# A change to a kernel

A Trainium2 kernel in raw Bass for eight cores. Each change is traced through the code before it is run; then its result is given, and at the end why.

## The inputs

From the reference program:

~~~python
D_MODEL = 2048
BATCH = 4
SEQ = 2048
DEPTH = 1
CHUNK = 64
D_CONV = D_MODEL // 2
CONV_K = 3
D_POOL = D_MODEL // 2
POOL_WINDOWS = (2, 4, 8, 16)
N_POOL_GROUPS = len(POOL_WINDOWS)
POOL_GROUP_W = D_POOL // N_POOL_GROUPS
POOL_GROUP_OUT = D_MODEL // N_POOL_GROUPS
D_FF = ((8 * D_MODEL // 3 + 255) // 256) * 256
D_IN = 3 * D_CONV + D_POOL + 2 * D_MODEL
EPS = 1e-6
kernel_name = "hybrid_shortconv_multipool_gated_block"
def setup_inputs(seed: int = 0) -> dict:
    key = jax.random.key(seed)
    ks = jax.random.split(key, 16)
    f32 = jnp.float32
    L = DEPTH
    nrm = lambda k, shape, fan_in: jax.random.normal(k, shape, f32) * (fan_in ** -0.5)
    return {
        "x": jax.random.normal(ks[0], (BATCH, SEQ, D_MODEL), f32),
        "norm1_g": 1.0 + 0.02 * jax.random.normal(ks[1], (L, D_MODEL), f32),
        "w_in": nrm(ks[2], (L, D_MODEL, D_IN), D_MODEL),
        "b_gate": 0.01 * jax.random.normal(ks[3], (L, 2 * D_MODEL), f32),
        "conv_w": nrm(ks[4], (L, CONV_K, D_CONV), CONV_K),
        "conv_b": 0.01 * jax.random.normal(ks[5], (L, D_CONV), f32),
        "w_a_out": nrm(ks[6], (L, D_CONV, D_MODEL), D_CONV),
        "w_pool": nrm(ks[7], (L, N_POOL_GROUPS, POOL_GROUP_W, POOL_GROUP_OUT), POOL_GROUP_W),
        "pool_scale": 1.0 + 0.02 * jax.random.normal(ks[8], (L, D_MODEL), f32),
        "w_o": nrm(ks[9], (L, D_MODEL, D_MODEL), D_MODEL),
        "norm2_g": 1.0 + 0.02 * jax.random.normal(ks[10], (L, D_MODEL), f32),
        "w_ffn_gate": nrm(ks[11], (L, D_MODEL, D_FF), D_MODEL),
        "w_ffn_up": nrm(ks[12], (L, D_MODEL, D_FF), D_MODEL),
        "w_ffn_down": nrm(ks[13], (L, D_FF, D_MODEL), D_FF),
        "final_g": 1.0 + 0.02 * jax.random.normal(ks[14], (D_MODEL,), f32),
    }
~~~

## The kernel

This version passes the check below. Parts that the changes do not touch are left out, as marked.

~~~python
from contextlib import ExitStack
import numpy as np
import concourse.bass as bass
import concourse.mybir as mybir
from concourse.bass_utils import run_bass_kernel_spmd
F32 = mybir.dt.float32
BF16 = mybir.dt.bfloat16
I32 = mybir.dt.int32
AF = mybir.ActivationFunctionType
ALU = mybir.AluOpType
NCORES = 8
D = 2048
# ... lines 13 to 16 left out
NB = 16
# ... lines 18 to 26 left out
XT = NB * 512
# ... lines 28 to 150 left out
    place, before, held, taken = {}, {}, {}, 0
# ... lines 152 to 168 left out
def sum_plan():
# ... lines 170 to 175 left out
    for n, g in GROUPS:
# ... lines 177 to 181 left out
        last = g == len(groups_of(n)) - 1
        nxt = last and n + 1 in STRASSEN and n + 1 != N_FF0 + NPL
# ... lines 184 to 221 left out
    def up(self, *key):
        self.n += self.step
        self.counts[key] = self.n
        return self.step
    def at(self, *key):
        return self.counts.get(key, self.step)
# ... lines 228 to 231 left out
def build(counts):
# ... lines 233 to 242 left out
    with ExitStack() as es:
# ... lines 244 to 255 left out
        ps = es.enter_context(nc.psum_tensor("ps", [128, 4096], F32))
# ... lines 257 to 259 left out
        VD = signal("vector_done")
        AD = signal("scalar_done")
# ... lines 262 to 265 left out
        LX = [signal("x_landed%d" % i, 16) for i in range(8)]
        LX1 = [signal("residual_landed%d" % i, 16) for i in range(16)]
        LW = [signal("weights_landed%d" % i, 16) for i in range(4)]
        LQ = [[signal("unit%d_part_landed%d" % (n, i), 16) for i in range(4)] for n in range(2)]
# ... lines 270 to 287 left out
        xsv = fa(64.25, 2 * XT).rearrange("p (h b t) -> p h b t", h=2, b=NB)
# ... lines 289 to 296 left out
        xsg = [ba(32, 8192).rearrange("p (b t) -> p b t", t=512), ba(136.5, 8192).rearrange("p (b t) -> p b t", t=512)]
# ... lines 298 to 314 left out
        G1, G2, GF = 80, 96, 112
        def PW(c):
            return prm[:, c:c + 1]
# ... lines 318 to 337 left out
        def actv(slot, op):
            return ba(120 + 7 * slot + AO[op], 512)
        def kq(b, h):
            return ("1" if b < 8 else "2") + str(h + 1)
        def xpiece(h, b):
            return (h * NB + b) // 4
        def first_norm_on_gpsimd(h, b):
            return b % 4 == 3 and h * NB + b != 15
        ring = [("sc1", h, b) for h, b in [(0, b) for b in range(NB)] + [(1, b) for b in range(NB)]
                if first_norm_on_gpsimd(h, b)]
        SQ2 = []
        for j in range(9):
            SQ2 += [(0, j + 7), (1, j + 7), (1, j - 1)] if j else []
            SQ2 += [(0, j)] if j < 8 else []
        SQ2 = [k for k in SQ2 if k not in ((0, 0), (1, 8))]
        ring += [("sq2", h, b) for h, b in SQ2]
        ring += [("sc2", h, b) for h in (1, 0) for b in range(3, NB, 4)]
        TE = {k: i % 2 for i, k in enumerate(ring)}
        TE_BEFORE = {k: ring[i - 2] if i > 1 else None for i, k in enumerate(ring)}
        SQB = [tE[0], tE[1], tS[0], tS[1], tD[0], tD[1]]
        ONES_LAST = (1, 3)
        def sqb(h, b):
            return SQB[((NB - 1) * h + b - 1) % 6]
        def te_free(act, *key):
            was = TE_BEFORE[key]
            if was is None:
                return
            if was == ("sq2", 1, 7):
                sig = MM
            else:
                sig = GD
            act.wait_ge(sig.h, sig.at(*was))
        def last_dn(c):
            n = max(i for i, u in enumerate(UNITS) if u[:2] == ("dn", c))
            return "p", n, 1, 3
        def chunk_of_pair(p):
            return max(c for c in range(NCH) if PAIR0[c] <= p)
        def sync_program(sp):
            sp.dma_start(out=xh, in_=x_d[:, 0:XH]).then_inc(LH.h, LH.up("x"))
# ... lines 377 to 384 stand in the diff
            sp.wait_ge(MM.h, MM.at("p", 31, 0, 1))
            load_residual(sp, 0, 0)
            load_residual(sp, 0, 2)
            sp.wait_ge(MM.h, MM.at("p", 31, 0, 2))
            load_residual(sp, 0, 8)
            sp.wait_ge(MM.h, MM.at("p", 31, 0, 5))
            load_residual(sp, 1, 0)
            sp.wait_ge(MM.h, MM.at("p", 31, 0, 4))
            load_residual(sp, 1, 8)
            sp.wait_ge(MM.h, MM.at("p", 32, 0, 7))
            for h, b0 in ((0, 10), (1, 10), (1, 2), (0, 4)):
                load_residual(sp, h, b0)
            sp.wait_ge(MM.h, MM.at("p", 34, 0, 1))
            for h, b0 in ((0, 12), (1, 12), (1, 4), (0, 6)):
                load_residual(sp, h, b0)
            sp.wait_ge(MM.h, MM.at("p", 36, 0, 1))
            for h, b0 in ((0, 14), (1, 14), (1, 6)):
                load_residual(sp, h, b0)
            for h in range(2):
                for b in range(NB):
                    if b in FINAL_GPSIMD[h]:
                        sp.wait_ge(GD.h, GD.at("out", h, b))
                    else:
                        sp.wait_ge(VD.h, VD.at("out", h, b))
                    sp.dma_start(out=out_v[:, h, b, :], in_=x1v[:, h, b, :]).then_inc(OUT.h, OUT.up(h, b))
            sp.wait_ge(OUT.h, OUT.at(1, NB - 1))
        def load_residual(sp, h, b0):
            s = residual_load(h, b0)
            sp.dma_start(out=x1v[:, h, b0:b0 + 2, :], in_=xv4[:, h, b0:b0 + 2, :]).then_inc(s.h, s.up("x"))
        def residual_load(h, b):
            return LX1[(b % 8) // 2 * 4 + (0 if b < 8 else 2) + h]
        LAST_FACTOR = 0
        FINAL_GPSIMD = [{b - 2 for b in range(2, NB) if b % 4 == 1} | {NB - 1}, {b for b in range(NB) if b % 3 == 2}]
        C11_BY = {"cv": AD, "vb": AD, "b": VD, "gate": AD, "wo": VD, "ff": AD, "dn": AD}
        C12_BY = {"cv": VD, "vb": AD, "b": VD, "gate": AD, "wo": VD, "ff": AD, "dn": VD}
        C21_BY = {"cv": VD, "vb": AD, "b": VD, "gate": AD, "wo": VD, "ff": VD, "dn": VD}
        def run(pe, out, lhs, rhs, ks, first=0, last=None):
            ins = None
            for k in ks:
                ins = pe.matmul(out, lhs(k), rhs(k), start=(k == first), stop=(k == last), skip_group_check=True)
# ... lines 425 to 431 left out
        def weights_ready(pe, n, k):
            if n < 2:
                pe.wait_ge(LQ[n][k // 4].h, LQ[n][k // 4].at("x"))
            else:
                pe.wait_ge(LW[wslot(n)].h, LW[wslot(n)].at(n))
        def plain(pe, n, bks, mv, ks, key):
            weights_ready(pe, n, ks[-1])
            for w, B in enumerate(bks):
                ins = run(pe, bank(B), block_weights(n, w), mv, ks, 0, 15)
            ins.then_inc(MM.h, MM.up("pl", n, *key))
# ... lines 442 to 453 left out
        def xmv(h):
            return lambda k: xsg[h][:, k, :]
# ... lines 456 to 492 left out
        def moving_ready(pe, n, mn, last):
# ... lines 494 to 501 left out
            elif n == 32:
                j = 15 if last else 14
# ... lines 504 to 556 left out
        def halo_of(pe, n):
            kind, idx = UNITS[n]
            if kind == "cv":
                B = 6 + idx % 2
# ... lines 561 to 589 left out
            pe.wait_ge(LE[j % 2].h, LE[j % 2].at(j))
            if (j, half) == (0, 0):
                pe.wait_ge(VD.h, VD.at("c12", 15, 0))
                pe.wait_ge(AD.h, AD.at("v1halo", 14, 1))
            elif half == 0:
                pe.wait_ge(VD.h, VD.at("ya", j - 1, 1))
            else:
                pe.wait_ge(VD.h, VD.at("ya", j, 0))
            run(pe, bank(6), lambda k: wa[:, k, :], lambda k: bu[:, k, half * 512:half * 512 + 512], range(8), 0,
                7).then_inc(MM.h, MM.up("ya", j, half))
        def merge_b(pe, j, half):
            g = j // 4
            wp = exb[j % 2][:, 1024:1280].rearrange("p (k c) -> p k c", k=2)
            if half == 0 and j % 4 == 0:
                pe.wait_ge(VD.h, VD.at("pl", 2 * g + 1))
            if (j, half) == (0, 0):
                pe.wait_ge(VD.h, VD.at("halo", 13))
            elif half == 0:
                pe.wait_ge(VD.h, VD.at("yb", j - 1, 1))
            else:
                pe.wait_ge(VD.h, VD.at("yb", j, 0))
            run(pe, bank(7), lambda k: wp[:, k, :],
                lambda k: plv[g // 2][:, 2 * (g % 2) + k, half * 512:half * 512 + 512], range(2), 0, 1).then_inc(
                MM.h, MM.up("yb", j, half))
        def tensor_program(pe):
            pe.wait_ge(VD.h, VD.at("warmz"))
            for _ in range(24):
                pe.matmul(bank(5), warmz[:, 0:128], warmz, start=True, stop=True)
            pe.wait_ge(VD.h, VD.at("fold", 3))
            ones_sum(pe, bank(7)[:, 0:16], sqh[:, 0:16], True, True).then_inc(MM.h, MM.up("hss"))
            for _ in range(28):
                pe.matmul(bank(5), warmz[:, 0:128], warmz, start=True, stop=True)
            for q in range(4):
                pe.wait_ge(VD.h, VD.at("xs", 0, 4 * q + 3))
                plain(pe, 0, (0, 1), xmv(0), range(4 * q, 4 * q + 4), (0, q))
                for b in (4 * q + 1, 4 * q + 3):
                    pe.wait_ge(VD.h, VD.at("sqp", b))
                    ones_sum(pe, bank(6), sqr[b % 5], b == 1, b == NB - 1).then_inc(MM.h, MM.up("ss", 0, b))
            pe.wait_ge(VD.h, VD.at("halo"))
# ... lines 629 to 643 stand in the diff
            halo_rows(pe, 2, 6)
            pe.wait_ge(VD.h, VD.at("se", 1, 0, 2))
            plain(pe, 2, (2, 3), hmv(0), range(16), (0,))
            pe.wait_ge(VD.h, VD.at("se", 0, 1, 2))
            plain(pe, 3, (4, 5), hmv(0), range(16), (0,))
            pe.wait_ge(VD.h, VD.at("sc1", 1, 14))
            pe.wait_ge(GD.h, GD.at("sc1", 1, 15))
            plain(pe, 2, (0, 1), hmv(1), range(16), (1,))
            pe.wait_ge(AD.h, AD.at("vb0", 1, 0))
            plain(pe, 3, (2, 3), hmv(1), range(16), (1,))
            for n in range(4, 16):
                period(pe, n, 0, behind={0: lambda e, n=n: halo_of(e, n)})
            for j in range(16):
                behind = None
                if j:
                    behind = {1: lambda e, j=j: merge_a(e, j - 1, 0), 2: lambda e, j=j: merge_b(e, j - 1, 0),
                              4: lambda e, j=j: merge_a(e, j - 1, 1), 5: lambda e, j=j: merge_b(e, j - 1, 1)}
                period(pe, 16 + j, 0, behind=behind)
            first_output_unit(pe)
            for n in range(33, 40):
                period(pe, n, 0, early=n == 33)
            last_products(pe, 39, 0)
            pe.wait_ge(VD.h, VD.at("c12", 38, 0))
            for k0, k1 in ((0, 7), (8, 15), (7, 8), (15, 16)):
                pe.wait_ge(AD.h, AD.at("xg", k1 - 1))
                plain(pe, 40, (0, 1), xgm, range(k0, k1), (0, k0))
            pe.wait_ge(GD.h, GD.at("sq2", 0, 15))
            ones_sum(pe, bank(6), S2[:, 0, :], True, True).then_inc(MM.h, MM.up("ss2", 0))
            pe.wait_ge(GD.h, GD.at("sq2", 1, 15))
            ones_sum(pe, bank(7), S2[:, 1, :], True, False).then_inc(MM.h, MM.up("ss2", 1))
            pe.wait_ge(AD.h, AD.at("sq2", 1, 7))
            ones_sum(pe, bank(7), tE[TE["sq2", 1, 7]], False, True).then_inc(MM.h, MM.up("sq2", 1, 7))
            pe.wait_ge(VD.h, VD.at("c12", 39, 0))
            plain(pe, 41, (2, 3), xgm, range(16), (0,))
            plain(pe, 42, (4, 5), xgm, range(16), (0,))
            pe.wait_ge(VD.h, VD.at("fu", 0))
            for k0 in range(0, 16, 4):
                pe.wait_ge(VD.h, VD.at("sc2", 1, k0 + 2))
                pe.wait_ge(GD.h, GD.at("sc2", 1, k0 + 3))
                plain(pe, 40, (0, 1), nmv(1), range(k0, k0 + 4), (1, k0))
            pe.wait_ge(VD.h, VD.at("fu", 1))
            plain(pe, 41, (2, 3), nmv(1), range(16), (1,))
            pe.wait_ge(VD.h, VD.at("fu", 2))
            plain(pe, 42, (4, 5), nmv(1), range(16), (1,))
            pe.wait_ge(VD.h, VD.at("act", 0, 1))
            plain(pe, 43, (0, 1), nmv(1), range(16), (1,))
            pe.wait_ge(VD.h, VD.at("sc2", 0, 14))
            pe.wait_ge(GD.h, GD.at("sc2", 0, 15))
            plain(pe, 43, (6, 7), nmv(0), range(12), (0, 0))
            product(pe, 44, 0, 1)
            plain(pe, 43, (6, 7), nmv(0), range(12, 16), (0,))
# ... lines 695 to 758 left out
        def first_norm_sum(v, i):
            if i == 0:
                v.wait_ge(MM.h, MM.at("pl", 1, 0, 3))
                v.wait_ge(GD.h, GD.at("sc1", 1, 7))
                v.wait_ge(VD.h, VD.at("sc1", 1, 6))
            elif i == 1:
                v.wait_ge(GD.h, GD.at("sc1", 1, 15))
                v.wait_ge(VD.h, VD.at("sc1", 1, 14))
                v.wait_ge(VD.h, VD.at("h", 0, 1))
            elif i == 2:
                v.wait_ge(VD.h, VD.at("se", 1, 1, 2))
                v.wait_ge(VD.h, VD.at("h", 1, 1))
            else:
                v.wait_ge(MM.h, MM.at("pl", 3, 1))
                v.wait_ge(VD.h, VD.at("h", 0, 1))
            for k in range(2):
                pair_sums(v, Hv, k, BSPEC[i], ("h", i, k))
# ... lines 776 to 786 left out
        def weight_sum(v, n, i):
            name, a, c, op = ASPEC[i]
            v.wait_ge(LW[wslot(n)].h, LW[wslot(n)].at(n))
            if n >= 16 and i == 2:
                v.wait_ge(VD.h, VD.at("w", n, 0))
            else:
                was = SUM_BEFORE[n, i]
                if was is not None:
                    m = was[0]
                    v.wait_ge(MM.h, MM.at("p", m, len(groups_of(m)) - 1, PROD_OF[ASPEC[was[1]][0]]))
                elif n >= 16:
                    v.wait_ge(MM.h, MM.at("p", 11, 0, 4))
                if i == 1:
                    v.wait_ge(VD.h, VD.at("w", n, 0))
                elif i == 3:
                    v.wait_ge(VD.h, VD.at("w", n, 1))
            v.tensor_tensor(out=weight(n, name), in0=weight(n, a), in1=weight(n, c), op=op).then_inc(
                VD.h, VD.up("w", n, i))
# ... lines 805 to 825 left out
        def conv_tap(v, j, k):
# ... lines 827 to 831 left out
            v.scalar_tensor_tensor(out=R3[s], in0=R2[s][:, 16 - k:1040 - k], scalar=PW((24 + 16 if k == 1 else 32) + j),
# ... lines 833 to 869 left out
        def spare_work(v, n, g, s):
            for what in SUMS[n, g][s]:
                if what[0] == "w":
                    weight_sum(v, what[1], what[2])
# ... lines 874 to 879 left out
                else:
                    first_norm_sum(v, what[1])
# ... lines 882 to 892 left out
        def gated_b(v, j, half):
# ... lines 894 to 900 left out
            v.scalar_tensor_tensor(out=sg, in0=bank(7), scalar=PW(64 + j), in1=sg, op0=ALU.mult,
# ... lines 902 to 1032 left out
            if merge is not None:
                gated_a(v, merge, 0)
            spare_work(v, n, g, 1)
            if prev is not None:
                third_block(v, *prev)
            if merge is not None:
                gated_b(v, merge, 0)
                merged(v, merge, 0)
            spare_work(v, n, g, 2)
            if prev is not None:
                second_block(v, *prev)
            if merge is not None:
                gated_a(v, merge, 1)
            spare_work(v, n, g, 3)
            if merge is not None:
                gated_b(v, merge, 1)
                merged(v, merge, 1)
            first_block(v, n, g)
            spare_work(v, n, g, 4)
        def last_blocks(v, n, g):
            difference(v, n, g)
            fourth_block(v, n, g)
            third_block(v, n, g)
            second_block(v, n, g)
        def scale_for_first(v, h, b):
            v.wait_ge(LX[xpiece(h, b)].h, LX[xpiece(h, b)].at("x"))
            v.tensor_scalar(out=xsg[h][:, b, :], in0=xsv[:, h, b, :], scalar1=PW(G1 + b), scalar2=None,
                            op0=ALU.mult).then_inc(VD.h, VD.up("xs", h, b))
        def first_norm(v, h, b):
            if first_norm_on_gpsimd(h, b):
                return
            v.wait_ge(AD.h, AD.at("r", h))
            v.scalar_tensor_tensor(out=Hv[kq(b, h)][:, b % 8, :], in0=xsv[:, h, b, :], scalar=PW(G1 + b),
                                   in1=bank(6 + h), op0=ALU.mult, op1=ALU.mult).then_inc(VD.h, VD.up("sc1", h, b))
        def second_norm(v, h):
            v.wait_ge(AD.h, AD.at("r2", h))
            for b in range(NB):
                if b % 4 != 3:
                    v.scalar_tensor_tensor(out=Mv[kq(b, h)][:, b % 8, :], in0=x1v[:, h, b, :], scalar=PW(G2 + b),
# ... lines 1072 to 1078 stand in the diff
            if was is not None:
                v.wait_ge(VD.h, VD.at("se", *was, 2))
            for k, B in enumerate((Bc, Bv)):
                v.tensor_tensor(out=tD[k], in0=bank(B), in1=S1[:, half, :], op=ALU.mult).then_inc(
                    VD.h, VD.up("se", s, half, k))
            v.wait_ge(VD.h, VD.at("se", s, half, 1))
            v.tensor_tensor(out=R2e[s][:, 16 + half * 512:528 + half * 512], in0=tD[0], in1=tD[1],
                            op=ALU.mult).then_inc(VD.h, VD.up("se", s, half, 2))
        def first_halo_in(v, s, B, o):
            if s:
                v.wait_ge(VD.h, VD.at("hcv", 0))
            v.wait_ge(MM.h, MM.at("halo", s))
            if s:
                v.wait_ge(AD.h, AD.at("v1halo", 2, 1))
            v.tensor_scalar(out=hc16[:, :], in0=bank(B)[:, o:o + 16], scalar1=1.0, scalar2=None,
                            op0=ALU.mult).then_inc(VD.h, VD.up("hc", s))
            v.wait_ge(VD.h, VD.at("hc", s))
            v.tensor_tensor(out=R2e[s][:, 0:16], in0=bank(B)[:, o + 16:o + 32], in1=hc16[:, :],
                            op=ALU.mult).then_inc(VD.h, VD.up("hcv", s))
        def second_pair(v, q):
            b = 4 * q + 3
            v.wait_ge(AD.h, AD.at("sq", 1, b))
            v.tensor_tensor(out=sqr[b % 5], in0=sqr[b % 5], in1=sqr[(b - 1) % 5], op=ALU.add).then_inc(
                VD.h, VD.up("sqq", b))
        def first_conv_taps(v, s, half):
            o = R3e[s][:, half * 512:half * 512 + 512]
            a, b = 16 + half * 512, 528 + half * 512
            v.wait_ge(AD.h, AD.at("c0", s, half))
            v.scalar_tensor_tensor(out=o, in0=R2e[s][:, a - 2:b - 2], scalar=PW(32 + s), in1=o, op0=ALU.mult,
                                   op1=ALU.add).then_inc(VD.h, VD.up("tap0", s, half, 2))
            v.wait_ge(VD.h, VD.at("tap0", s, half, 2))
            v.scalar_tensor_tensor(out=o, in0=R2e[s][:, a - 1:b - 1], scalar=PW(40 + s), in1=o, op0=ALU.mult,
                                   op1=ALU.add).then_inc(VD.h, VD.up("tap0", s, half, 1))
        def first_bu(v, half, banks):
            v.wait_ge(MM.h, MM.at("pl", 3, half))
            if half == 0:
                v.wait_ge(GD.h, GD.at("sc1", 1, 15))
            for j, B in enumerate(banks):
                v.wait_ge(VD.h, VD.at("tap0", j, half, 1))
                v.tensor_tensor(out=bu[:, j, half * 512:half * 512 + 512], in0=bank(B),
                                in1=R3e[j][:, half * 512:half * 512 + 512], op=ALU.mult).then_inc(
                    VD.h, VD.up("bu", j, half))
        def ff_unnormed(v, f, Bg, Bu, p):
            last = {0: (40, 0, 15), 1: (41, 0), 2: (42, 0)}[f]
            v.wait_ge(MM.h, MM.at("pl", *last))
# ... lines 1124 to 1131 left out
            v.tensor_tensor(out=actv(slot_of(f // 2), "11" if f % 2 == 0 else "21"), in0=tS[p], in1=tD[p],
                            op=ALU.mult).then_inc(VD.h, VD.up("act", f, 0))
        def ff_normed(v, f, h, Bu, p):
            v.wait_ge(AD.h, AD.at("silu", f, h))
            v.tensor_tensor(out=actv(slot_of(f // 2), ("1" if f % 2 == 0 else "2") + str(h + 1)), in0=bank(Bu),
                            in1=tS[p], op=ALU.mult).then_inc(VD.h, VD.up("act", f, h))
        def final_vector(v, h, b):
            if b in FINAL_GPSIMD[h]:
                return
            v.wait_ge(AD.h, AD.at("rf" if h else "SF", h))
            x = x1v[:, h, b, :]
            v.scalar_tensor_tensor(out=x, in0=x, scalar=PW(GF + b), in1=bank(LAST_FACTOR if h else 6), op0=ALU.mult,
                                   op1=ALU.mult).then_inc(VD.h, VD.up("out", h, b))
        def last_residual(v, h, b):
            v.wait_ge(MM.h, MM.at("dl", h, b, KL - 1))
            add_residual(v, h, b, bank(last_banks()[h * NB + b]), ("dl", h, b))
        def vector_program(v):
            v.memset(warmz, 0.0).then_inc(VD.h, VD.up("warmz"))
            v.memset(ones[:, :], 1.0).then_inc(VD.h, VD.up("ones"))
            for i, w in enumerate((128, 64, 32, 16)):
                if i == 0:
                    v.wait_ge(AD.h, AD.at("sqh"))
                else:
                    v.wait_ge(VD.h, VD.at("fold", i - 1))
                v.tensor_tensor(out=sqh[:, 0:w], in0=sqh[:, 0:w], in1=sqh[:, w:2 * w], op=ALU.add).then_inc(
                    VD.h, VD.up("fold", i))
            v.wait_ge(LC.h, LC.at("x"))
            v.tensor_tensor(out=xh3, in0=xh3, in1=prm[:, G1:G1 + 16].unsqueeze(2).to_broadcast([128, 16, 16]),
                            op=ALU.mult).then_inc(VD.h, VD.up("xh"))
            v.wait_ge(VD.h, VD.at("xh"))
            v.wait_ge(AD.h, AD.at("rh"))
            v.tensor_tensor(out=hTh, in0=xh3, in1=rh[:, :].unsqueeze(1).to_broadcast([128, 16, 16]),
                            op=ALU.mult).then_inc(VD.h, VD.up("halo"))
            for q in range(4):
                for b in range(4 * q, 4 * q + 4):
                    scale_for_first(v, 0, b)
                for b in (4 * q + 1, 4 * q + 3):
                    v.wait_ge(AD.h, AD.at("sq", 0, b))
# ... lines 1170 to 1212 stand in the diff
            spare_work(v, 32, 0, 0)
            gated_a(v, 15, 0)
            fourth_block(v, 31, 0)
            spare_work(v, 32, 0, 1)
            gated_b(v, 15, 0)
            merged(v, 15, 0)
            gated_b(v, 15, 1)
            gated_a(v, 15, 1)
            merged(v, 15, 1)
            for i in (1, 3, 2):
                merge_sum(v, 15, i)
            spare_work(v, 32, 0, 2)
            spare_work(v, 32, 0, 3)
            first_block(v, 32, 0)
            spare_work(v, 32, 0, 4)
            for n in range(33, 40):
                group(v, n, 0)
            last_blocks(v, 39, 0)
            second_norm(v, 1)
            ff_unnormed(v, 0, 0, 1, 0)
            ff_unnormed(v, 1, 2, 3, 1)
            ff_unnormed(v, 2, 4, 5, 0)
            second_norm(v, 0)
            ff_normed(v, 0, 1, 1, 0)
            ff_normed(v, 1, 1, 3, 1)
            second_norm_sum(v, 0)
            ff_normed(v, 2, 1, 5, 0)
            second_norm_sum(v, 1)
            for i in range(2):
                weight_sum(v, 44, i)
            ff_normed(v, 3, 1, 1, 1)
            second_norm_sum(v, 3)
            weight_sum(v, 44, 2)
            second_norm_sum(v, 2)
            ff_normed(v, 3, 0, 7, 1)
            weight_sum(v, 44, 3)
            for n, g in GROUPS:
                if n >= 44:
# ... lines 1251 to 1263 left out
        def factor(a, B, S, h, first, key):
            a.wait_ge(MM.h, MM.at(*first))
            a.activation(out=bank(B), in_=bank(B), func=AF.Ln, scale=1.0 / D, bias=EPS).then_inc(
                AD.h, AD.up("ln" + key, h))
            a.wait_ge(AD.h, AD.at("ln" + key, h))
            a.activation(out=S[:, h, :], in_=bank(B), func=AF.Exp, scale=-0.5).then_inc(AD.h, AD.up("S" + key, h))
            a.wait_ge(AD.h, AD.at("S" + key, h))
            a.activation(out=bank(B), in_=bank(B), func=AF.Exp, scale=-0.5).then_inc(
                AD.h, AD.up("r" if key == "1" else "r" + key, h))
        def first_square(a, h, b):
            a.wait_ge(LX[xpiece(h, b)].h, LX[xpiece(h, b)].at("x"))
            if (h, b) == (1, 0):
                a.activation(out=S1[:, 1, :], in_=xsv[:, h, b, :], func=AF.Square).then_inc(AD.h, AD.up("sq", h, b))
# ... lines 1277 to 1291 left out
            a.activation(out=sqr[b % 5], in_=xsv[:, h, b, :], func=AF.Square).then_inc(AD.h, AD.up("sq", h, b))
        def first_norm_gain(a, h, b):
# ... lines 1294 to 1296 left out
            a.activation(out=tE[TE["sc1", h, b]], in_=xsv[:, h, b, :], func=AF.Copy, scale=PW(G1 + b)).then_inc(
# ... lines 1298 to 1309 left out
        def first_conv(a, s, half):
            a.wait_ge(VD.h, VD.at("se", s, half, 2))
            a.activation(out=R3e[s][:, half * 512:half * 512 + 512], in_=R2e[s][:, 16 + half * 512:528 + half * 512],
                         func=AF.Identity, scale=PW(48 + s), bias=PW(56 + s)).then_inc(AD.h, AD.up("c0", s, half))
# ... lines 1314 to 1320 left out
        def conv_first_tap(a, j, n):
            s = j % 2
            a.wait_ge(VD.h, VD.at("c12", n, 0))
            a.activation(out=R3[s], in_=R2[s][:, 16:1040], func=AF.Identity, scale=PW(48 + j),
                         bias=PW(56 + j)).then_inc(AD.h, AD.up("ct", j))
# ... lines 1326 to 1375 left out
        def residual_square(a, h, b, done):
            a.wait_ge(VD.h, VD.at(*done))
            if h == 0:
                a.activation(out=xgv[:, b, :], in_=x1v[:, 0, b, :], func=AF.Copy, scale=PW(G2 + b)).then_inc(
# ... lines 1380 to 1386 left out
        def behind_third(a, n, g):
# ... lines 1388 to 1393 left out
            elif kind == "gate":
# ... lines 1395 to 1397 left out
                a.activation(out=gtB[p], in_=bank(Z), func=AF.Sigmoid, bias=PW(16 + u[1])).then_inc(
                    AD.h, AD.up("c21", n, g))
                a.wait_ge(VD.h, VD.at("g", n, g))
                a.activation(out=tD[p], in_=tD[p], func=AF.Sigmoid, bias=PW(16 + u[1])).then_inc(
# ... lines 1402 to 1404 left out
        def behind_second(a, n, g):
# ... lines 1406 to 1413 left out
            elif kind == "gate":
# ... lines 1415 to 1417 left out
                a.activation(out=tS[p], in_=bank(Y), func=AF.Sigmoid, bias=PW(u[1])).then_inc(
# ... lines 1419 to 1432 left out
        def behind_first(a, n, g):
# ... lines 1434 to 1447 left out
            if kind == "gate":
                a.activation(out=tE[p], in_=bank(X), func=AF.Sigmoid, bias=PW(u[1])).then_inc(
# ... lines 1450 to 1487 left out
        def second_norm_gain(a, h):
            for b in range(3, NB, 4):
                te_free(a, "sc2", h, b)
                a.activation(out=tE[TE["sc2", h, b]], in_=x1v[:, h, b, :], func=AF.Copy, scale=PW(G2 + b)).then_inc(
                    AD.h, AD.up("sc2", h, b))
        def ff_silu(a, f, h, B, p, last, was):
            a.wait_ge(MM.h, MM.at("pl", *last))
# ... lines 1495 to 1502 left out
                i = (NB - 1) * h + b - 1 - 6
                if i >= 0:
                    was = divmod(i, NB - 1)
                    was = (was[0], was[1] + 1)
                    if was[1] >= NB - ONES_LAST[was[0]]:
                        a.wait_ge(MM.h, MM.at("sqf", *was))
                    else:
                        a.wait_ge(GD.h, GD.at("sqf", *was))
                a.activation(out=sqb(h, b), in_=x, func=AF.Square).then_inc(AD.h, AD.up("sqf", h, b))
            if h == 1 and b in FINAL_GPSIMD[1]:
                a.wait_ge(AD.h, AD.at("sqf", h, b))
                final_gain(a, h, b)
        def final_factor(a, h):
            B = bank(6 + h)
            a.wait_ge(MM.h, MM.at("sqf", h, NB - 1))
            a.activation(out=B, in_=B, func=AF.Ln, scale=1.0 / D, bias=EPS).then_inc(AD.h, AD.up("lnf", h))
            a.wait_ge(AD.h, AD.at("lnf", h))
            if h == 0:
                a.activation(out=B, in_=B, func=AF.Exp, scale=-0.5).then_inc(AD.h, AD.up("rf", h))
                a.wait_ge(AD.h, AD.at("rf", h))
                a.copy(out=SF[:, h, :], in_=B).then_inc(AD.h, AD.up("SF", h))
            else:
                a.wait_ge(VD.h, VD.at("dl", 1, NB - 1))
                a.activation(out=bank(LAST_FACTOR), in_=B, func=AF.Exp, scale=-0.5).then_inc(AD.h, AD.up("rf", h))
                a.activation(out=SF[:, h, :], in_=B, func=AF.Exp, scale=-0.5).then_inc(AD.h, AD.up("SF", h))
        def final_gain(a, h, b):
            if b in FINAL_GPSIMD[h]:
                x = x1v[:, h, b, :]
                a.activation(out=x, in_=x, func=AF.Copy, scale=PW(GF + b)).then_inc(AD.h, AD.up("fs", h, b))
        def scalar_program(a):
            a.wait_ge(LH.h, LH.at("x"))
            a.activation(out=sqh, in_=xh, func=AF.Square).then_inc(AD.h, AD.up("sqh"))
            a.wait_ge(MM.h, MM.at("hss"))
            a.activation(out=rh[:, :], in_=bank(7)[:, 0:16], func=AF.Ln, scale=1.0 / D, bias=EPS).then_inc(
                AD.h, AD.up("lnh"))
            a.wait_ge(AD.h, AD.at("lnh"))
            a.activation(out=rh[:, :], in_=rh[:, :], func=AF.Exp, scale=-0.5).then_inc(AD.h, AD.up("rh"))
            for b in range(NB):
                first_square(a, 0, b)
# ... lines 1542 to 1551 stand in the diff
                    first_norm_gain(a, 0, 4 * q + 3)
            factor(a, 7, S1, 1, ("ss", 1, 15), "1")
            for b in range(3, NB, 4):
                first_norm_gain(a, 1, b)
            pool_halo(a, 2)
            first_values(a, 0, (2, 3))
            for half in range(2):
                for s in range(2):
                    first_conv(a, s, half)
            first_values(a, 1, (0, 1))
            for n in range(4, 40):
                group_scalar(a, n, 0)
            behind_third(a, 39, 0)
            behind_second(a, 39, 0)
            factor(a, 7, S2, 1, ("sq2", 1, 7), "2")
            factor(a, 6, S2, 0, ("ss2", 0), "2")
            second_norm_gain(a, 1)
            for f in range(3):
                a.wait_ge(VD.h, VD.at("fg", f))
                a.activation(out=tD[f % 2], in_=tD[f % 2], func=AF.Silu).then_inc(AD.h, AD.up("silu0", f))
            second_norm_gain(a, 0)
            ff_silu(a, 0, 1, 0, 0, (40, 1, 12), (2, 0))
            ff_silu(a, 1, 1, 2, 1, (41, 1), (1, 0))
            ff_silu(a, 2, 1, 4, 0, (42, 1), (0, 1))
            ff_silu(a, 3, 1, 0, 1, (43, 1), (1, 1))
            seed_second_bank(a, 44, 0)
            ff_silu(a, 3, 0, 6, 1, (43, 0), (3, 1))
            for n, g in GROUPS:
                if n >= 44:
                    group_scalar(a, n, g)
                if n == N_DL - 1:
                    behind_third(a, n, g)
                    behind_second(a, n, g)
            for b in range(NB):
                last_square(a, 0, b)
            for b in range(NB):
                if b == 1:
                    final_factor(a, 0)
                last_square(a, 1, b)
# ... lines 1591 to 1595 left out
        def load_weights(g, n):
            if n >= len(UNITS):
                return
            off, sz = JOFF[UNITS[n]]
            m = before_in_slot(n)
            if n in (4, 5):
                g.wait_ge(MM.h, MM.at("pl", 0, 1, 3) if n == 4 else MM.at("halo", 1))
            elif 2 <= m < 4:
                g.wait_ge(MM.h, MM.at("pl", m, 1))
            elif m >= 4:
                if 40 <= m < 44:
                    g.wait_ge(MM.h, MM.at("pl", m, *((1, 12) if m == 40 else (0,) if m == 43 else (1,))))
                else:
                    g.wait_ge(MM.h, MM.at("p", m, len(groups_of(m)) - 1, 4))
                    g.wait_ge(VD.h, VD.at("w", m, 3))
            g.dma_start(out=ba(RAW[wslot(n)], sz), in_=wpack[:, off:off + sz]).then_inc(
                LW[wslot(n)].h, LW[wslot(n)].up(n))
        def load_behind(g, m):
            for n in range(m + 3, m + 5):
                if n < len(UNITS) and n != N_DL + 3 and n > 7 and before_in_slot(n) == m:
                    load_weights(g, n)
        def load_part(g, n, q):
            off = JOFF[UNITS[n]][0] + 1024 * q
            g.dma_start(out=ba(RAW[n], 1024, 1024 * q), in_=wpack[:, off:off + 1024]).then_inc(
                LQ[n][q].h, LQ[n][q].up("x"))
# ... lines 1621 to 1642 left out
            for b in range(3, NB, 4):
                g.wait_ge(AD.h, AD.at("sc2", h, b))
                g.tensor_tensor(out=Mv[kq(b, h)][:, b % 8, :], in0=tE[TE["sc2", h, b]], in1=S2[:, h, :],
                                op=ALU.mult).then_inc(GD.h, GD.up("sc2", h, b))
        def add_square(g, h, b):
            g.wait_ge(AD.h, AD.at("sq2", h, b))
            order = [k for k in SQ2 if k[0] == h]
            i = order.index((h, b))
            if i:
                g.wait_ge(GD.h, GD.at("sq2", *order[i - 1]))
            g.tensor_tensor(out=S2[:, h, :], in0=S2[:, h, :], in1=tE[TE["sq2", h, b]], op=ALU.add).then_inc(
                GD.h, GD.up("sq2", h, b))
        def add_last_square(g, h, b):
            if 0 < b < NB - ONES_LAST[h]:
                g.wait_ge(AD.h, AD.at("sqf", h, b))
                if b > 1:
                    g.wait_ge(GD.h, GD.at("sqf", h, b - 1))
                g.tensor_tensor(out=SF[:, h, :], in0=SF[:, h, :], in1=sqb(h, b), op=ALU.add).then_inc(
                    GD.h, GD.up("sqf", h, b))
        def wo_add(g, n):
            j = block_of(n, 0)
            g.wait_ge(residual_load(1, j + 8).h, residual_load(1, j + 8).at("x"))
            g.wait_ge(VD.h, VD.at("f", n, 0))
            x = x1v[:, 1, j + 8, :]
            g.tensor_tensor(out=x, in0=tD[PAR[n, 0]], in1=x, op=ALU.add).then_inc(GD.h, GD.up("r", n, 0))
        def down_fourth(g, n, i):
            g.wait_ge(VD.h, VD.at("g", n, i))
            x = x1v[:, 1, block_of(n, i) + 8, :]
            g.tensor_tensor(out=x, in0=tD[PAR[n, i]], in1=x, op=ALU.add).then_inc(GD.h, GD.up("c22", n, i))
        def down_first(g, n, i):
            g.wait_ge(AD.h, AD.at("c11", n, i))
            x = x1v[:, 0, block_of(n, i), :]
            g.tensor_tensor(out=x, in0=tE[PAR[n, i]], in1=x, op=ALU.add).then_inc(GD.h, GD.up("c11", n, i))
        def final_gpsimd(g, h, b):
            if b in FINAL_GPSIMD[h]:
                x = x1v[:, h, b, :]
                g.wait_ge(AD.h, AD.at("SF", h))
                g.wait_ge(AD.h, AD.at("fs", h, b))
# ... lines 1681 to 1697 stand in the diff
                first_norm_factor(g, 1, b)
            load_weights(g, 6)
            load_weights(g, 7)
            for n in range(5, 32):
                load_behind(g, n - 1)
                if n in (13, 14):
                    load_mix(g, n - 13)
                elif n > 16:
                    load_mix(g, n - 16 + 1)
            for n in range(32, 40):
                j = n - 32
                if j:
                    wo_add(g, n - 1)
                if j > 1:
                    add_square(g, 0, j - 1)
                load_behind(g, n - 1)
                if j:
                    add_square(g, 0, j + 7)
                    if j > 1:
                        add_square(g, 1, j + 7)
                    add_square(g, 1, j - 1)
            wo_add(g, 39)
            add_square(g, 0, 7)
            load_behind(g, 39)
            add_square(g, 0, 15)
            add_square(g, 1, 15)
            second_norm_factor(g, 1)
            load_behind(g, 40)
            load_behind(g, 41)
            second_norm_factor(g, 0)
            load_behind(g, 42)
            load_behind(g, 43)
            for n, i in GROUPS:
                if n >= 45:
                    prev = prev_of(n, i)
                    if prev is not None and UNITS[prev[0]][0] == "dn":
                        down_fourth(g, *prev)
                    if i == 0:
                        load_behind(g, n - 1)
# ... lines 1737 to 1752 left out
        def _(sp):
            sync_program(sp)
# ... lines 1755 to 1767 left out
def make_in_maps(inputs):
    f = lambda a: np.ascontiguousarray(np.asarray(a, dtype=np.float32))
    x = f(inputs["x"])
    B, S, _ = x.shape
# ... lines 1772 to 1798 left out
    in_maps, (B, S) = make_in_maps(inputs)
# ... lines 1800 to 1804 left out
~~~

## The check

Each version is built for the chip and then run in the instruction-level simulator with its race detector on. The run must end, and the outputs must be finite and agree with the reference within bounds. A version can fail by a data race, a semaphore race, a deadlock, NaN or inf, wrong values, a read of memory that it has not written, or a refusal by the build. The simulator fills memory that was never written with NaN and refuses most reads of bytes that still belong to an earlier tile.

## Change 1, to the kernel above

~~~diff
--- before.py
+++ after.py
@@ -377,8 +377,10 @@
             sp.dma_start(out=prm[:, :], in_=prm_d[:, :]).then_inc(LC.h, LC.up("x"))
             for q in range(8):
                 h, b0 = divmod(q * 4, NB)
-                if q > 2:
-                    sp.wait_ge(LX[q - 3].h, LX[q - 3].at("x"))
+                if q > 1:
+                    sp.wait_ge(LX[q - 2].h, LX[q - 2].at("x"))
+                if q in (4, 5):
+                    sp.wait_ge(LQ[1][2 * q - 8].h, LQ[1][2 * q - 8].at("x"))
                 sp.dma_start(out=xsv[:, h, b0:b0 + 4, :], in_=x_d[:, XH + q * 2048:XH + (q + 1) * 2048]).then_inc(
                     LX[q].h, LX[q].up("x"))
             sp.dma_start(out=pos_sb[:, :], in_=pos16[:, :]).then_inc(LP.h, LP.up("x"))
@@ -629,15 +631,16 @@
             halo_rows(pe, 0, 7)
             for q in range(4):
                 plain(pe, 1, (2, 3), xmv(0), range(4 * q, 4 * q + 4), (0, q))
+            for q in range(4):
                 pe.wait_ge(VD.h, VD.at("xs", 1, 4 * q + 3))
-                pe.wait_ge(AD.h, AD.at("xs", 1, 4 * q + 1))
+                pe.wait_ge(AD.h, AD.at("xs", 1, 4 * q + 2))
                 plain(pe, 0, (4, 5), xmv(1), range(4 * q, 4 * q + 4), (1, q))
                 if q:
                     second_ones(pe, q - 1)
-            pe.wait_ge(VD.h, VD.at("se", 0, 0, 2))
-            plain(pe, 1, (0, 1), xmv(1), range(8), (1, 0))
+                else:
+                    pe.wait_ge(VD.h, VD.at("se", 0, 0, 2))
+                plain(pe, 1, (0, 1), xmv(1), range(4 * q, 4 * q + 4), (1, q))
             second_ones(pe, 3)
-            plain(pe, 1, (0, 1), xmv(1), range(8, 16), (1, 1))
             pe.wait_ge(VD.h, VD.at("sc1", 0, 15))
             pe.wait_ge(GD.h, GD.at("sc1", 0, 11))
             halo_rows(pe, 1, 6, 64)
@@ -1072,7 +1075,7 @@
                                            in1=bank(6 + h), op0=ALU.mult, op1=ALU.mult).then_inc(
                         VD.h, VD.up("sc2", h, b))
         def first_conv_in(v, s, half, Bc, Bv):
-            last = {(0, 0): (0, 0, 3), (1, 0): (1, 0, 3), (0, 1): (0, 1, 3), (1, 1): (1, 1, 1)}[s, half]
+            last = {(0, 0): (0, 0, 3), (1, 0): (1, 0, 3), (0, 1): (0, 1, 3), (1, 1): (1, 1, 3)}[s, half]
             was = {(0, 0): None, (1, 0): (0, 0), (0, 1): (1, 0), (1, 1): (0, 1)}[s, half]
             v.wait_ge(MM.h, MM.at("pl", *last))
             v.wait_ge(AD.h, AD.at("S1", half))
@@ -1170,43 +1173,42 @@
                     v.tensor_tensor(out=sqr[b % 5], in0=sqr[b % 5], in1=sqr[(b - 1) % 5], op=ALU.add).then_inc(
                         VD.h, VD.up("sqp", b))
             first_halo_in(v, 0, 7, 0)
+            for b in range(3):
+                first_norm(v, 0, b)
             for q in range(4):
-                for b in (0, 2, 3):
+                for b in (0, 3):
                     scale_for_first(v, 1, 4 * q + b)
                 if q:
                     second_pair(v, q - 1)
-                if q == 1:
+                    for b in range(4 * q, 4 * q + 3):
+                        first_norm(v, 0, b)
+                else:
                     first_conv_in(v, 0, 0, 0, 1)
-                for b in ((0, 1), (2,), (4, 5, 6), (8, 9, 10))[q]:
-                    first_norm(v, 0, b)
             second_pair(v, 3)
-            for b in range(12, 16):
-                first_norm(v, 0, b)
+            first_norm(v, 0, 15)
             first_conv_in(v, 1, 0, 2, 3)
-            for b in range(8):
+            first_conv_in(v, 0, 1, 4, 5)
+            for b in range(16):
                 first_norm(v, 1, b)
-            first_conv_in(v, 0, 1, 4, 5)
             first_conv_in(v, 1, 1, 0, 1)
-            for b in range(8, 16):
-                first_norm(v, 1, b)
+            for i in range(2):
+                first_norm_sum(v, i)
+            for i in range(2):
+                weight_sum(v, 4, i)
+            first_halo_in(v, 1, 6, 64)
+            for s in range(2):
+                first_conv_taps(v, s, 0)
+            first_bu(v, 0, (4, 5))
+            for s in range(2):
+                first_conv_taps(v, s, 1)
+            first_bu(v, 1, (2, 3))
+            first_norm_sum(v, 2)
             v.wait_ge(LP.h, LP.at("x"))
             for g, w in enumerate(POOL_W):
                 v.tensor_scalar(out=cnt_sb[:, g * 16:(g + 1) * 16], in0=pos_sb[:, :], scalar1=float(w), scalar2=None,
                                 op0=ALU.min).then_inc(VD.h, VD.up("cnt", g))
             v.wait_ge(VD.h, VD.at("cnt", 3))
             v.reciprocal(out=inv_sb[:, :], in_=cnt_sb[:, :]).then_inc(VD.h, VD.up("inv"))
-            first_halo_in(v, 1, 6, 64)
-            first_conv_taps(v, 0, 0)
-            first_conv_taps(v, 1, 0)
-            first_norm_sum(v, 0)
-            first_bu(v, 0, (4, 5))
-            first_norm_sum(v, 1)
-            for i in range(2):
-                weight_sum(v, 4, i)
-            first_conv_taps(v, 0, 1)
-            first_conv_taps(v, 1, 1)
-            first_norm_sum(v, 2)
-            first_bu(v, 1, (2, 3))
             for n in range(4, 32):
                 group(v, n, 0)
             difference(v, 31, 0)
@@ -1542,10 +1544,10 @@
             factor(a, 6, S1, 0, ("ss", 0, 15), "1")
             a.wait_ge(LC.h, LC.at("x"))
             for q in range(4):
-                b = 4 * q + 1
                 a.wait_ge(LX[4 + q].h, LX[4 + q].at("x"))
-                a.activation(out=xsg[1][:, b, :], in_=xsv[:, 1, b, :], func=AF.Copy, scale=PW(G1 + b)).then_inc(
-                    AD.h, AD.up("xs", 1, b))
+                for b in (4 * q + 1, 4 * q + 2):
+                    a.activation(out=xsg[1][:, b, :], in_=xsv[:, 1, b, :], func=AF.Copy, scale=PW(G1 + b)).then_inc(
+                        AD.h, AD.up("xs", 1, b))
                 for b in range(4 * q, 4 * q + 4):
                     first_square(a, 1, b)
                 if q < 3:
@@ -1681,17 +1683,19 @@
                 g.tensor_tensor(out=x, in0=x, in1=SF[:, h, :], op=ALU.mult).then_inc(GD.h, GD.up("out", h, b))
         def gpsimd_program(g):
             for q in range(4):
+                if q > 1:
+                    g.wait_ge(LX[q - 2].h, LX[q - 2].at("x"))
                 load_part(g, 0, q)
             g.wait_ge(LX[2].h, LX[2].at("x"))
             for q in range(4):
                 load_part(g, 1, q)
-            g.wait_ge(LX[5].h, LX[5].at("x"))
-            load_weights(g, 2)
-            load_weights(g, 3)
             for q in range(4):
                 second_squares(g, q)
                 if q < 3:
                     first_norm_factor(g, 0, 4 * q + 3)
+                if q < 2:
+                    g.wait_ge(LX[5 + q].h, LX[5 + q].at("x"))
+                    load_weights(g, 2 + q)
             load_weights(g, 4)
             load_weights(g, 5)
             for b in range(3, NB, 4):
~~~

### Trace

1. Hunks, in order.
 - sync_program: x pieces wait on LX[q-2]; q = 4, 5 also wait on LQ[1][0] and LQ[1][2].
 - tensor_program: unit 1 half 0 completes first. Half 1 then alternates unit 0 (banks 4, 5) and unit 1 (banks 0, 1) per quarter, with new keys ("pl",1,1,0..3). The AD wait moves to xs(1,4q+2). second_ones(3) now comes after all of unit 1.
 - first_conv_in: the (1,1) key becomes (1,1,3).
 - vector_program: block 4q+2 scaling is dropped; first_norm, first_conv_in, the sums, halo, taps, first_bu and the count work are reordered (banks 0-7, Hv, tD, R2e, R3e, bu).
 - scalar_program: it scales blocks 4q+1 and 4q+2 into xsg[1].
 - gpsimd_program: part loads wait on LX[0] and LX[1]; load_weights(2) and (3) move behind second_squares(0) and (1) with LX[5] and LX[6].

2. Can the DMA waits form a cycle? Sync q=4 needs LX[2] and LQ[1][0]. GpSimd issues LQ[1][0] after its four unit 0 parts, which need LX[0] and LX[1], and after LX[2]. Sync issues LX[0..2] with waits only on LX[0]. At q=5, LQ[1][2] needs nothing further. No cycle. Each semaphore still receives the one transfer under its key.

3. Is every xsg[1] block written once? VectorE does 4q and 4q+3, ScalarE does 4q+1 and 4q+2: sixteen blocks. PE waits for VD xs(1,4q+3), which VectorE counts after 4q, and for AD xs(1,4q+2), counted after 4q+1. ScalarE waits LX[4+q] and LC before reading. Closed by those two waits.

4. Can the quarter loop deadlock? At q=0 PE waits xs(1,3) and xs(1,2), runs banks 4, 5, then waits se(0,0,2). VectorE issues that pair in q=0's `else`, after its two scales, and it needs only ("pl",0,0,3), S1 half 0 and its own work. The factor behind S1 needs ss(0,15), which PE issued before the loop.
 A middle trip, q=2: second_pair(1) needs sq(1,7), from ScalarE's q=1. PE's second_ones(1) follows xs(1,11) and xs(1,10), both issued before ScalarE's q=2 squares. The last trip leaves second_ones(3) behind ("pl",1,1,3). The inner waits of second_ones and of most of first_square are left out. No cycle shows in the printed order.

5. Does accumulation in banks 0, 1 hold? start is at k == 0 only, so q=0 starts both banks and q=1..3 add. The se(0,0,2) wait puts VectorE's reads of the first contents before that start. Banks 4 and 5 accumulate between, in other banks. The renamed key (1,1,3) exists, so `at` does not fall back to its default. Holds.

6. VectorE now runs first_norm(1,8..15) before first_conv_in(1,1). Could Hv be written over inputs that unit 1 still reads? Each first_norm(1,b) waits `AD.at("r", 1)`. That follows ss(1,15), which second_ones(3) should count (its body is left out), now behind ("pl",1,1,3). The Trainium skill's TensorE page says matmuls start and complete in program order, so unit 1's plain matmuls have finished. Closes.

7. Are all first_norm blocks of half 0 still done before bank 6 is reused? 0-2, then 4-6, 8-10, 12-14, then 15; 3, 7 and 11 are GpSimd's. PE waits sc1(0,15) before halo_rows(1,6,64). This closes for bank 6.

8. The same question for banks 0 and 1. The reader is `first_conv_in(v, 1, 1, 0, 1)`: two tensor_tensor instructions with in0=bank(0) and bank(1), counted as se(1,1,0) and se(1,1,1). The next writer is `plain(pe, 2, (0, 1), hmv(1), range(16), (1,))`, whose k=0 matmul restarts each bank.
 PE's waits up to that writer: sc1(0,15), GD sc1(0,11), se(1,0,2), se(0,1,2), sc1(1,14), GD sc1(1,15), and the unit 2 and 3 weights.
 Before the change VectorE issued first_conv_in(1,1) and then first_norm(1,8..15). VD at sc1(1,14) therefore lay above se(1,1,2), and this one wait also released banks 0 and 1.
 Now VectorE issues first_conv_in(1,0), first_conv_in(0,1), first_norm(1,0..14) and only then first_conv_in(1,1). The value for sc1(1,14) is reached before se(1,1,0), the next VectorE instruction. Block 15 of half 1 belongs to GpSimd, so VectorE has no later sc1.

9. Does another chain order these reads before PE?
 - se(0,1,2) is below even sc1(1,0).
 - GD sc1(1,15) depends on ScalarE's gain and the S1 factor, which depend on ss(1,15); no link to se(1,1,·) is printed.
 - load_weights(4) and (5), in front on GpSimd's queue, wait only on MM values.
 - AD vb0(1,0) comes from first_values(0), issued before first_conv(1,1) and its wait for se(1,1,2). PE waits for it only after the unit 2 matmuls into banks 0, 1.
 - halo_rows is left out, but its calls precede the explicit se waits, and its known prerequisites are written at the call sites.
 So nothing printed orders VectorE's reads of banks 0 and 1 before PE's rewrite. The Trainium skill's PSUM page demands a guard per bank × quadrant, for a TensorE write against a VectorE read.

10. Is the pair merely late enough in practice? PE has unit 2 and unit 3 half 0 to run first, and GD sc1(1,15) also takes time, so the values may usually be right. Elapsed time is no ordering, however, and the check has a race detector.

11. Remaining places, briefly. first_norm_sum(0) keeps its own waits on ("pl",1,0,3) and GD sc1(1,7). first_norm_sum(1) waits GD sc1(1,15). Neither needs first_halo_in. first_norm_sum(2) waits se(1,1,2), now above ("pl",1,1,3). weight_sum(4,0..1) loses the earlier first_bu(0) in front of it; its destinations are left out, so nothing is concluded. first_halo_in(1) waits v1halo(2,1), which ScalarE issues without a printed need of the later VectorE work. The inv work moves behind first_bu but stays before group 4.

12. The finding is step 8: moving first_conv_in(1,1) behind first_norm(1,14) removes the only ordering that protected banks 0 and 1 from unit 2's second half. The DMA waits and the quarter loop showed no cycle, so the run should get that far. The expected failure is a data race on PSUM between VectorE's se(1,1) reads and PE's unit 2 matmuls. The doubt left lies in the unprinted halo_rows body.

Verdict before the run: it fails with a data race (chance of passing: 8 in 100).

### Result

The version failed with a data race.

~~~text
PsumBankConflict: PSUM bank conflict (core 0): PE WRITE(ps) and the earlier DVE READ(ps) both use PSUM bank 0, partitions 0-31, and nothing orders them: the earlier instruction is DVE instruction #81 and engine PE is only synchronized with DVE instructions through #80.
Prior Instruction I-2274 : DVE TensorTensor out=[dt.float32@arena_set+49664:[[52224, 128], [1, 512]]] in=[dt.float32@ps_set:[[4096, 128], [1, 512]], dt.float32@arena_set+13824:[[52224, 128], [1, 512]]] op=AluOpType.mult  update:S[vector_done]++1
Current Instruction I-7033 :  PE Matmult out=[dt.float32@ps_set:[[4096, 128], [1, 512]]] in=[dt.bfloat16@arena_set+4096:[[104448, 128], [1, 512]], dt.bfloat16@arena_set+88064:[[104448, 128], [1, 128]]] start_tensor_calc=True stop_tensor_calc=False tile_size=(128, 128) tile_position=(0, 0) 
~~~

## Trying a fix

Step 8 found it: DVE #81 is se(1,1,0), reading bank 0, and #80 is sc1(1,14), PE's last VD wait. PE needs se(1,1,1) to cover bank 1 too. Unit 4 likely lost bank guards similarly: hcv(1) and first_bu(0) now follow weight_sum(4,·); bu(1,0) covers banks 4-6.

~~~diff
--- before.py
+++ after.py
@@ -650,9 +650,10 @@
             pe.wait_ge(VD.h, VD.at("se", 0, 1, 2))
             plain(pe, 3, (4, 5), hmv(0), range(16), (0,))
-            pe.wait_ge(VD.h, VD.at("sc1", 1, 14))
+            pe.wait_ge(VD.h, VD.at("se", 1, 1, 1))
             pe.wait_ge(GD.h, GD.at("sc1", 1, 15))
             plain(pe, 2, (0, 1), hmv(1), range(16), (1,))
             pe.wait_ge(AD.h, AD.at("vb0", 1, 0))
             plain(pe, 3, (2, 3), hmv(1), range(16), (1,))
+            pe.wait_ge(VD.h, VD.at("bu", 1, 0))
             for n in range(4, 16):
                 period(pe, n, 0, behind={0: lambda e, n=n: halo_of(e, n)})
~~~

VectorE counts se(1,1,1) after sc1(1,14), so the new value keeps the Hv guarantee and adds both bank reads. It needs only ("pl",1,1,3), S1 and earlier work, so no cycle arises. The bu(1,0) wait needs ("pl",3,0) and ScalarE's taps, all before unit 4. The remaining risk is a hidden order loss: weight_sum(4,0..1) and first_norm_sum(1) now write before first_bu(0), and their destinations are left out. Chance of passing: 72 in 100.

The patched version passed the check.

The run confirms the two waits together, in the simulator and not on a chip. The first cures the race and keeps the new order. The bu(1,0) wait guesses at left-out waits of unit 4, and no run shows that it is needed; it gives up any overlap of unit 4's matmuls with `first_bu(v, 0, (4, 5))`. "ScalarE's taps" is false: `first_conv_taps(v, s, 0)` runs on VectorE, and ScalarE supplies c0.

## Why change 1 failed

The deciding rule comes from the message and the Trainium skill's PSUM page: accesses by two engines to one bank and quadrant need a guard. Before the change that guard was a side effect of VectorE's order. That page reports a collision error and wrong read data on trn2 when a TensorE write overlaps a VectorE read. No run on a chip shows whether the two overlap there.

The trace in hindsight. The forecast before the run was right, and step 8 decided it. Step 4 is false where it says of xs(1,11) and xs(1,10) "both issued before ScalarE's q=2 squares": only block 10 is on ScalarE; VectorE scales block 11, and no printed line orders it against those squares. The finding does not rest on this. Step 1 is false where it calls all of ("pl",1,1,0..3) new: the removed lines already counted ("pl",1,1,0) and ("pl",1,1,1), for eight blocks each, so only 2 and 3 are new keys. Steps 4, 6 and 9 leaned on unprinted bodies of `second_ones`, `first_values` and `halo_rows`. The message settles the `halo_rows` doubt, since PE was synchronized with DVE only through #80. Step 10's "usually be right" is a guess about timing, not run.

To carry over. When one engine's instructions are reordered, list the waits elsewhere that count on its semaphore, and check that each access they were silently covering, in PSUM or in SBUF, still comes before the awaited count or is ordered by another chain.
